# A change to a kernel

A Trainium2 kernel in raw Bass. Each change is traced through the code before it is run; then its result is given, and at the end why.

## The inputs

From the reference program:

~~~python
D_MODEL = 1024
BATCH = 1
SEQ = 512
DEPTH = 2
GRID_W = 64
CTX_LEN = 256
HEAD_DIM = 64
N_GROUPS = 4
GROUP_WIDTH = D_MODEL // N_GROUPS
MIX_WIDTH = N_GROUPS * GROUP_WIDTH
N_HEADS = GROUP_WIDTH // HEAD_DIM
N_KV_HEADS = N_HEADS // 2
KV_WIDTH = N_KV_HEADS * HEAD_DIM
WIN = 128
BLOCK = 128
NA_ROWS = 8
NA_COLS = 16
HGRN_CHUNK = 64
D_FF = 256 * ((8 * D_MODEL // 3 + 255) // 256)
CONV_W = 3
ROPE_BASE = 10000.0
ALPHA = (2 * DEPTH) ** 0.25
BETA = (8 * DEPTH) ** -0.25
EPS = 1e-6
IN_SPLIT = (GROUP_WIDTH, KV_WIDTH, KV_WIDTH,
            GROUP_WIDTH, KV_WIDTH, KV_WIDTH,
            GROUP_WIDTH, GROUP_WIDTH, GROUP_WIDTH, GROUP_WIDTH, GROUP_WIDTH,
            GROUP_WIDTH, GROUP_WIDTH, GROUP_WIDTH)
IN_WIDTH = sum(IN_SPLIT)
kernel_name = 'hybrid_parallel_groups_dit_block'
_drawn_inputs = setup_inputs
def setup_inputs(seed: int = 0) -> dict:
    key = jax.random.key(seed)
    ks = jax.random.split(key, 19)
    f32 = jnp.float32
    nrm = lambda k, shape, s: jax.random.normal(k, shape, f32) * s
    return {
        'x': nrm(ks[0], (BATCH, SEQ, D_MODEL), 1.0),
        'c': nrm(ks[1], (BATCH, D_MODEL), 1.0),
        'ctx': nrm(ks[2], (BATCH, CTX_LEN, D_MODEL), 1.0),
        'c_ctx': nrm(ks[3], (D_MODEL,), 1.0),
        'w_mod': nrm(ks[4], (DEPTH, D_MODEL, 6 * D_MODEL), 0.5 * D_MODEL ** -0.5),
        'b_mod': nrm(ks[5], (DEPTH, 6 * D_MODEL), 0.02),
        'w_in': nrm(ks[6], (DEPTH, D_MODEL, IN_WIDTH), D_MODEL ** -0.5),
        'w_out': nrm(ks[7], (DEPTH, MIX_WIDTH, D_MODEL), BETA * MIX_WIDTH ** -0.5),
        'ln_g': 1.0 + nrm(ks[8], (DEPTH, 2, D_MODEL), 0.02),
        'ln_b': nrm(ks[9], (DEPTH, 2, D_MODEL), 0.02),
        'attn_sink': nrm(ks[10], (DEPTH, N_HEADS), 1.0),
        'qk_norm': 1.0 + nrm(ks[11], (DEPTH, 2, HEAD_DIM), 0.02),
        'hgrn_lb_logits': nrm(ks[12], (2, DEPTH, GROUP_WIDTH), 1.0),
        'hgrn_onorm': 1.0 + nrm(ks[13], (DEPTH, GROUP_WIDTH), 0.02),
        'na_rpb': nrm(ks[14], (DEPTH, N_HEADS, 2 * NA_ROWS - 1, 2 * NA_COLS - 1), 0.1),
        'ffn_w_up': nrm(ks[15], (DEPTH, D_MODEL, 2 * D_FF), D_MODEL ** -0.5),
        'ffn_conv_w': nrm(ks[16], (DEPTH, CONV_W, 2 * D_FF), CONV_W ** -0.5),
        'ffn_conv_b': nrm(ks[17], (DEPTH, 2 * D_FF), 0.02),
        'ffn_w_down': nrm(ks[18], (DEPTH, D_FF, D_MODEL), BETA * D_FF ** -0.5),
    }
def setup_inputs(seed=0):
    import zlib
    import numpy as np
    out = dict(_drawn_inputs(seed))
    spreads = {}
    factors = {'ctx': 6.257,
     'c_ctx': 2.754,
     'b_mod': 5.721,
     'attn_sink': 64.0,
     'qk_norm': 8.0,
     'hgrn_lb_logits': 8.0,
     'hgrn_onorm': 47.695,
     'na_rpb': 64.0,
     'ffn_conv_b': 8.0}
    for name, (base, spread) in spreads.items():
        noise = np.random.default_rng([zlib.crc32(name.encode()), seed]).standard_normal(out[name].shape)
        drawn = base * np.exp(spread * noise) if base else spread * noise
        out[name] = jnp.asarray(drawn.astype(out[name].dtype))
    for name, factor in factors.items():
        out[name] = (out[name] * factor).astype(out[name].dtype)
    return out
~~~

## The kernel

This version passes the check below. Parts that the changes do not touch are left out, as marked.

~~~python
import concourse.bass as bass
from concourse import mybir
from contextlib import ExitStack
import math
D_MODEL, SEQ, CTX, DEPTH = 1024, 512, 256, 2
P = 128
KT = D_MODEL // P
TOK = SEQ + CTX
NLT, NCT = SEQ // P, CTX // P
NT = NLT + NCT
HEADS, HD = 4, 64
D_FF = 256 * ((8 * D_MODEL // 3 + 255) // 256)
FT = D_FF // P
# ... lines 14 to 17 left out
LEVELS = 7
# ... lines 19 to 34 left out
EARLY = 5
# ... lines 36 to 66 left out
    jobs, at = [], 0.0
# ... lines 68 to 74 left out
def weight_splits(l):
# ... lines 76 to 78 left out
    for key, _, at in jobs:
# ... lines 80 to 84 left out
    for at in own_slots:
        opening = max(jobs_at[at][0], jobs_at[at - 1][-1]) if at else -1
        behind[opening] = at + 1
    for at in range(own_slots[-1] + 2, len(order)):
        b, need = begin[at - 1], begin[at]
        for q in range(PIECES):
            i = b + 2 if order[at] == QD else b + 1 + (q // 2 if need >= b + 3 else 0)
# ... lines 92 to 98 stand in the diff
    for l in range(DEPTH):
        own, beside = mixer_jobs(l)
# ... lines 101 to 128 left out
        kind, l = key[:2]
# ... lines 130 to 141 left out
def hybrid_backbone(nc, weights, x, ctx_in, consts, masks, params, bias_d, ln_rows, kept, out):
# ... lines 143 to 150 left out
    def sem(name):
        return stack.enter_context(nc.semaphore(name))
    with stack:
        H = sb("H", NT * D_MODEL)
        X = sb("X", KT * TOK)
        U = sb("U", 21504)
        W = sb("W", 9984)
        WR = sb("WR", RING * SLOT)
        CN = sb("CN", 1024)
        MK = sb("MK", 2 * LEVELS * 64, u8)
        PR = sb("PR", 1312)
        MOD = sb("MOD", DEPTH * 96)
        SC = sb("SC", 104)
        ST = sb("ST", 4 * 32 + 64 + 64)
# ... lines 165 to 175 left out
        h3 = H[:, :].rearrange("p (t d) -> p t d", t=NT)
# ... lines 177 to 186 left out
        cq, ci = uview(0, 2, TOK), uview(1536, NT, 256)
# ... lines 188 to 202 left out
        lbl = PR[:, 464:472].rearrange("p (l e) -> p l e", l=DEPTH)
        qkn = PR[:, 472:728].rearrange("p (l w d) -> p l w d", l=DEPTH, w=2)
        onorm = PR[:, 728:1240].rearrange("p (l c) -> p l c", l=DEPTH)
        sinkv = PR[:, 1240:1248].rearrange("p (l h) -> p l h", l=DEPTH)
        scv = SC[:, 0:16].rearrange("p (k v) -> p k v", k=KT)
        lb4 = SC[:, 16:24].rearrange("p (l e) -> p l e", l=DEPTH)
        oml4 = SC[:, 24:32].rearrange("p (l e) -> p l e", l=DEPTH)
        lbt = SC[:, 32:48].rearrange("p (a e) -> p a e", a=4)
        cexp = SC[:, 48:64]
# ... lines 212 to 247 left out
        EX = [W[:, i * 1152:(i + 1) * 1152].rearrange("p (e t) -> p e t", e=9) for i in range(2)]
        QE = [W[:, 2304 + i * 1024:2304 + (i + 1) * 1024] for i in range(2)]
        QL = [q[:, P:].rearrange("p (m t) -> p m t", m=LEVELS) for q in QE]
        KE = [W[:, 4352 + i * 1024:4352 + (i + 1) * 1024].rearrange("p (e t) -> p e t", e=8) for i in range(2)]
        YB = [W[:, 6400 + i * 256:6400 + (i + 1) * 256] for i in range(2)]
        QK = [W[:, 6912 + i * 128:6912 + (i + 1) * 128] for i in range(4)]
        KB = [W[:, 7424 + i * 128:7424 + (i + 1) * 128] for i in range(4)]
        CB = [W[:, 7936 + i * 128:7936 + (i + 1) * 128] for i in range(2)]
        AT = [[W[:, 8192 + (2 * d + i) * 256:8192 + (2 * d + i + 1) * 256].rearrange("p (h t) -> p h t", h=2)
# ... lines 257 to 261 left out
        PT = [W[:, 3072 + i * 1536:3072 + (i + 1) * 1536] for i in range(2)]
        RB = [W[:, 6144 + i * 256:6144 + (i + 1) * 256] for i in range(2)]
        stat = ST[:, 0:128].rearrange("p (q s h) -> p q s h", q=4, s=8)
        lnp_of = lambda m: W[:, 1536:3584] if m % 2 else U[:, FT * TOK - 2048:FT * TOK]
# ... lines 266 to 271 left out
        bnb = ST[:, 0:96].rearrange("p (r c) -> p r c", r=6)
        ross = ST[:, 192:192 + 24]
        DEC = ST[:, 216:220]
        nsink = ST[:, 236:244].rearrange("p (l h) -> p l h", l=DEPTH)
        at = [W[:, 1536 + i * 768:1536 + (i + 1) * 768] for i in range(2)]
        vt = [W[:, 3072 + i * 768:3072 + (i + 1) * 768] for i in range(2)]
# ... lines 278 to 283 stand in the diff
        e_lb = sem("e_lb")
# ... lines 285 to 287 left out
        out_stored = sem("out_stored")
        dve_step = sem("dve_step")
# ... lines 290 to 333 left out
        lnr = sem("lnr")
# ... lines 335 to 341 stand in the diff
        kd_in = sem("kd_in")
        fine = sem("fine")
        atd = sem("atd")
        o_sum = sem("o_sum")
# ... lines 346 to 368 left out
        acc_sum = sem("acc_sum")
# ... lines 370 to 378 stand in the diff
        conv_done = sem("conv_done")
        gate_ready = sem("gate_ready")
        hid_ready = sem("hid_ready")
        zeroed = sem("zeroed")
# ... lines 383 to 437 left out
        units = []
# ... lines 439 to 454 left out
        beside, pieces_at = {}, {}
# ... lines 456 to 556 left out
        tiles_before = [sum(tiles(l) for l, _ in res[:m]) for m in range(5)]
# ... lines 558 to 597 left out
        splits = [weight_splits(l) for l in range(DEPTH)]
# ... lines 599 to 626 left out
        def unit_end(l):
            us = [u for u in units if u.l <= l]
# ... lines 629 to 642 left out
        def restored_by(m):
            return sum(restored[:m])
        def turned(u, hh):
            return bank(2 + 2 * (u.g % 2) + hh)[:, LEVELS * 64:LEVELS * 64 + 64]
        def later(a, u, w):
            return a.rearrange("p (n f t) -> p n f t", f=2, t=w)[:, :, 1 - u.d, :]
# ... lines 649 to 662 stand in the diff
                    sp.wait_ge(acc_sum, 2 * tiles_before[2 * key[1]])
# ... lines 664 to 671 stand in the diff
                place, count, _ = PLAN[SLOT_AT[key]]
# ... lines 673 to 687 left out
            def mod_sums(mac, out4):
                pe.wait_ge(mac_done, mac - (24 + EARLY - MOD_FIRST))
# ... lines 690 to 809 left out
            def project(l, j, piece):
                if piece == 0:
                    if j.freed:
                        pe.wait_ge(job_act, j.freed)
                    pe.wait_ge(in_low, pieces_to(l, j.order, PIECES - 1))
                    con = j.b if j.kind == "feat" else 2 * j.a >= NLT
                    if con:
                        pe.wait_ge(x_ctx, KT * (l + 1))
                    pe.wait_ge(xl_pool, POOL_K * (2 * l + 1 + con))
                    pe.wait_ge(xl_dve, (KT - POOL_K) * (2 * l + 1 + con))
                if j.kind == "tok":
                    i, ks = piece // 2, range(4 * (piece % 2), 4 * (piece % 2) + 4)
                else:
                    i, ks = 0, range(2 * piece, 2 * piece + 2)
                for k in ks:
                    for n, (wl, xl) in enumerate(((False, False), (True, False), (False, True))):
                        mm = job_product(j, i, k, wl, xl, start=(k == 0 and n == 0), stop=(k == KT - 1 and n == 2))
                if piece < PIECES - 1:
                    return
                mm.then_inc(job_sum, 1)
                for n in j.mods:
                    mod_columns(n)
                for q in j.turns:
                    pe.wait_ge(roped, q.r + 1)
                    if q.r >= 1:
                        pe.wait_ge(qk_in, q.r)
                    tb = bank(7)
                    r3 = rot[q.r % 2].rearrange("p (i c) -> p i c", i=2)
                    if q.slot in (QA, QB):
                        for g in range(2):
                            for i in range(2):
                                mm = pe.transpose(tb[:, g * 256 + i * P:g * 256 + (i + 1) * P],
                                                  r3[:, i, g * P:(g + 1) * P], ident)
                    else:
                        for i in range(2):
                            mm = pe.transpose(tb[:, i * P:(i + 1) * P], r3[:, i, 0:P], ident)
                    mm.then_inc(rot_tp, 1)
            def hgrn(l):
                us = units_of[l]
# ... lines 849 to 852 left out
                def score_maps(u):
                    par = u.g % 2
                    pe.wait_ge(qe, u.no + 1)
                    pe.wait_ge(zeroed, l + 2)
# ... lines 857 to 862 left out
                    mm.then_inc(maps, 1)
# ... lines 864 to 868 left out
                def outputs(u):
# ... lines 870 to 872 left out
                    if u.no >= 1:
# ... lines 874 to 880 stand in the diff
                            pe.wait_ge(s_new, prev.ns + 1)
                        pe.matmul(ob[:, P:P + 2], QK[u.g % 4], sel, start=True, stop=True)
# ... lines 883 to 888 left out
                        mm.then_inc(o_sum, 1)
# ... lines 890 to 892 left out
                for i in range(len(us) + 1):
                    if i < len(us):
                        u = us[i]
                        pe.wait_ge(ke, u.g + 1)
                        if i >= 2:
                            if us[i - 2].out:
                                pe.wait_ge(atd, us[i - 2].no + 1)
                            if us[i - 2].state:
                                pe.wait_ge(kd_in, us[i - 2].ns + 1)
                        if u.out:
# ... lines 903 to 911 stand in the diff
                pe.wait_ge(job_act, jobs_of[l][-1].after[0])
# ... lines 913 to 1081 left out
            def ffn_up(l):
                us = ups_of[l]
# ... lines 1084 to 1099 left out
            for l in range(DEPTH):
                if l > 0:
                    pe.wait_ge(acc_read, 2 * tiles_before[2 * l])
# ... lines 1103 to 1107 left out
                pe.wait_ge(acc_read, 2 * tiles_before[2 * l + 1])
# ... lines 1109 to 1111 left out
            pe.wait_ge(acc_read, 2 * tiles_before[2 * DEPTH])
        @block.scalar
        def _(act):
            steps = [0]
            def step(ins):
                steps[0] += 1
                ins.then_inc(act_step, 1)
# ... lines 1119 to 1126 stand in the diff
                    act.wait_ge(mod_sum, n - 3)
                act.activation(modrow[:, n % 4, :], mod_bank(n)[:, 0:256], ACT.Copy).then_inc(mod_copied, 1)
# ... lines 1129 to 1131 left out
            def high_weights(l, at, q):
                place, count, _ = PLAN[SLOT_AT["in", l, ORDERS[l][at], 0]]
                if q == 0:
                    act.wait_ge(w_arrived[place], 16 * count)
                    if at >= 2:
                        act.wait_ge(job_sum, last_sum[l, at - 2])
                    elif l > 0 and at == 1:
                        act.wait_ge(acc_sum, 2 * tiles_before[2 * l])
                    if ORDERS[l][at] == QD:
                        act.wait_ge(roped, rope_end(l) - 1)
                    if ORDERS[l][at] == KD:
                        act.wait_ge(roped, rope_end(l))
                        act.wait_ge(rot_tp, rope_end(l))
                act.activation(high_piece(l, at, q), raw_piece(WR, l, at, q), ACT.Copy).then_inc(in_high, 1)
# ... lines 1146 to 1189 left out
            def take_projections(l, js):
                dest = {QC: lambda a: cq[:, a, :], FCF: lambda a: cz[0][:, a, :], FCB: lambda a: cz[1][:, a, :],
                        QD: lambda a: qT["D"][:, a, :], KD: lambda a: kT["D"][:, a, :]}
                tok_dest = {IC: ci, GC: cg, VD: vv["D"]}
                for n_j, j in enumerate(js):
                    if j.kind == "mod":
                        copy_mod(MOD_FIRST + j.mac - 1)
                    else:
                        act.wait_ge(job_sum, j.sum)
                        ps3 = bank(j.bank).rearrange("p (i c) -> p i c", i=2)
                        if j.kind == "feat":
                            lo, hi = (0, SEQ) if j.b == 0 else (SEQ, TOK)
                            func, sc = {QC: (ACT.Silu, 1.0), FCF: (ACT.Exp, -1.0), FCB: (ACT.Exp, -1.0)}.get(
                                j.slot, (ACT.Copy, 1.0))
                            ins = act.activation(dest[j.slot](j.a)[:, lo:hi], bank(j.bank)[:, 0:hi - lo], func, scale=sc)
                        elif j.rope:
                            if j.slot in (KVA, KVB):
                                v = vv["A" if j.slot == KVA else "B"]
                                act.activation(v[:, 2 * j.a:2 * j.a + 2, :], ps3[:, :, P:], ACT.Copy)
                            if j.r >= 3:
                                act.wait_ge(roped, j.r - 2)
                            ins = act.activation(raw_of(j), bank(j.bank), ACT.Copy)
                        else:
                            ins = act.activation(tok_dest[j.slot][:, 2 * j.a:2 * j.a + 2, :], ps3,
                                                 ACT.Silu if j.slot == GC else ACT.Copy)
                        ins.then_inc(job_act, 1)
                    if js is own_of[l]:
                        if l == 0 and j.kind != "mod" and j.sum == 3:
                            for k in range(KT):
                                high_context(l, k)
# ... lines 1220 to 1225 stand in the diff
                        tb = bank(7)
                        cols = slice(q.a * 256, q.a * 256 + 256)
                        if q.slot in (QA, QB):
                            ins = act.activation(qT[grp][:, :, cols], tb.rearrange("p (g t) -> p g t", g=2), ACT.Copy)
                        else:
                            ins = act.activation(kT[grp][:, 0, cols], tb[:, 0:256], ACT.Copy)
                        ins.then_inc(qk_in, 1)
            def hgrn(l):
                us = units_of[l]
                act.preload_act_table_set("natural_log_exp_and_others")
                for i in range(-3, len(us)):
                    if 0 <= i + 3 < len(us):
# ... lines 1238 to 1244 stand in the diff
                        act.wait_ge(subs, u.g + 1)
                        if u.g >= 2:
# ... lines 1247 to 1252 stand in the diff
                        if u.out:
                            for m in range(ACT_LEVELS):
                                w = P >> m
                                for n in range(P // w):
                                    ref = n * w + w // 2 - 1 + u.d
                                    act.activation(E[:, 1 + m, n * w:(n + 1) * w], cb[:, n * w:(n + 1) * w], ACT.Abs,
                                                   bias=cb[:, ref:ref + 1], scale=-1.0)
                            step(act.activation(E[:, 1 + ACT_LEVELS:8, :], E[:, 1 + ACT_LEVELS:8, :], ACT.Abs))
                            act.activation(E[:, 0, :], cb, ACT.Exp)
# ... lines 1262 to 1268 stand in the diff
                        if u.out:
                            act.wait_ge(fine, u.no + 1)
# ... lines 1271 to 1310 left out
            def attention(l):
                au = atts_of[l]
                for i in range(len(au) + 2):
                    for c in chunks_at[l, i]:
# ... lines 1315 to 1317 left out
                        if c.kind == "p":
                            if c.a.r - au[0].r >= 2:
                                act.wait_ge(o_pv, c.a.r - 1)
                            dst = PT[c.a.r % 2][:, c.lo * P:c.hi * P]
                        elif c.kind == "scan":
                            dst = x3[:, 4 + c.a, c.lo * P:c.hi * P]
                        else:
                            if c.a.quad - au[0].quad >= 2:
                                act.wait_ge(o_norm, c.a.quad - 1)
                            dst = RB[c.a.quad % 2]
# ... lines 1328 to 1356 left out
            def gates(m):
# ... lines 1358 to 1362 left out
                if i == 0:
# ... lines 1364 to 1366 left out
                    act.dma_start(lnp_of(m), ln_rows[m].partition_broadcast(P)).then_inc(ln_in, 16)
                else:
                    act.wait_ge(up_sum, 2 * FT * (l + 1))
                for q in k_tiles[m][2 - i:]:
                    if q.i == 2 + i:
                        if i == 1:
                            act.wait_ge(hid_ready, FT * (l + 1))
                        if m == 3:
                            act.dma_start(lnp_of(m), ln_rows[m].partition_broadcast(P)).then_inc(ln_in, 16)
# ... lines 1376 to 1379 left out
                if i == 0:
                    act.wait_ge(*before_up(l))
                    for u in ups_of[l][:2]:
# ... lines 1383 to 1394 stand in the diff
            def ffn(l):
# ... lines 1396 to 1403 left out
                for n_u, u in enumerate(real):
                    jg = FT * l + u.j
                    dst = (at, vt)[u.half][jg % 2]
# ... lines 1407 to 1414 left out
                    act.activation(dst[:, 0:n], PS[u.pos][:, 0:n], ACT.Identity, bias=convp[:, l, 3, jj:jj + 1],
                                   scale=convp[:, l, 1, jj:jj + 1]).then_inc(base_ready, 1)
# ... lines 1417 to 1422 left out
            for l in range(DEPTH):
                modulate(2 * l)
                take_projections(l, own_of[l])
                hgrn(l)
                attention(l)
                gates(2 * l)
# ... lines 1429 to 1438 stand in the diff
            def mark(ins):
                steps[0] += 1
                ins.then_inc(dve_step, 1)
            def step(ins):
                mark(ins)
                dve.wait_ge(dve_step, steps[0])
            dve.wait_ge(consts_in, 32)
            dve.memset(cond.rearrange("p k c -> p (k c)"), 0.0).then_inc(zeroed, 1)
            dve.tensor_reduce(pick, ident.rearrange("p (j c) -> p c j", j=4)[:, 0:2, :], AX, ALU.add)
# ... lines 1448 to 1468 stand in the diff
            dve.memset(mhalf, -0.5).then_inc(halves, 1)
            def mod_macs(key, mac):
# ... lines 1471 to 1475 left out
                for k in range(KT):
# ... lines 1477 to 1484 left out
                    if k < KT - 1:
                        dve.wait_ge(dve_step, steps[0])
# ... lines 1487 to 1513 left out
            def modulate(m):
                l, j0, with_ctx = stages[m]
                scale = lambda k, v: mod3[:, l, j0 + 8 + k, v:v + 1]
# ... lines 1517 to 1594 left out
            def rotate(j):
# ... lines 1596 to 1605 left out
                if j.slot in (QB, KVB):
# ... lines 1607 to 1615 left out
                    dst = ro.rearrange("p (i h d) -> p i h d", i=2, d=HD)[:, :, 0:heads, :] if plain else src4
# ... lines 1617 to 1629 left out
                for i in range(2):
# ... lines 1631 to 1639 left out
                    for f in range(2):
                        ins = dve.tensor_tensor(b5[:, :, :, f, :], s5[:, :, :, 1 - f, :],
                                                t5[:, :, f, :].unsqueeze(1).broadcast_to([P, heads, 2, HD // 4]), ALU.mult)
                        mark(ins)
                dve.wait_ge(dve_step, steps[0])
                for i in range(2):
# ... lines 1646 to 1656 stand in the diff
                    for n in j.mods:
                        dve.wait_ge(mod_sum, n + 1)
                        mod_out(n // 24, n % 24, mod_bank(n)[:, 256:260])
                    if j.is_e:
                        forget(j)
                    if pending:
                        rotate(pending.pop())
                    if j.rope:
                        square_heads(j)
                        pending.append(j)
                    if j.slot == GC:
                        dve.wait_ge(job_act, j.after[0])
                        for i in range(2):
                            g = cg[:, 2 * j.a + i, :]
                            dve.tensor_tensor(g, g, onorm[:, l, :], ALU.mult)
                assert not pending
            def forget(j):
                lo, hi = (0, SEQ) if j.b == 0 else (SEQ, TOK)
# ... lines 1675 to 1678 left out
                step(dve.tensor_scalar(z, z, 1.0, None, ALU.add))
                step(dve.reciprocal(z, z))
                dve.tensor_scalar(z, z, oml4[:, j.l, e:e + 1], lb4[:, j.l, e:e + 1], ALU.mult,
# ... lines 1682 to 1688 stand in the diff
                    if 0 <= i + 2 < len(us):
                        u = us[i + 2]
                        E, cb, ln = EX[u.g % 2], CB[u.g % 2], YB[u.g % 2]
                        dve.wait_ge(lnr, u.g + 1)
                        if u.g >= 2:
                            dve.wait_ge(expd, u.g - 1)
                            dve.wait_ge(ke, u.g - 1)
# ... lines 1696 to 1701 stand in the diff
                        if not u.out:
                            scan.then_inc(subs, 1)
                        else:
                            step(scan)
# ... lines 1706 to 1713 left out
                    nxt = us[i + 1] if 0 <= i + 1 < len(us) and us[i + 1].out else None
                    cur = us[i] if 0 <= i < len(us) and us[i].out else None
                    if nxt:
# ... lines 1717 to 1725 stand in the diff
                        dve.wait_ge(expd, u.g + 1)
                        dve.wait_ge(yk, u.g + 1)
                        if u.g >= 2:
                            w = units[u.g - 2]
                            if w.out:
                                dve.wait_ge(maps, w.no + 1)
                            if w.state:
                                dve.wait_ge(kdt, w.ns + 1)
                        lo = 0 if u.out else 7
                        dve.tensor_tensor(KE[u.g % 2][:, lo:8, :], EX[u.g % 2][:, 1 + lo:9, :],
                                          KB[u.g % 4].unsqueeze(1).broadcast_to([P, 8 - lo, P]), ALU.mult).then_inc(ke, 1)
                    if cur:
                        u = cur
                        if u.no >= 2:
                            dve.wait_ge(o_sum, u.no - 1)
                        dve.wait_ge(maps, u.no + 1)
# ... lines 1742 to 1828 left out
            def attention(l):
# ... lines 1830 to 1878 left out
                for i in range(len(au) + 3):
# ... lines 1880 to 1892 left out
                    for c in chunks_at.get((l, i), []):
                        if c.eng == "dve":
# ... lines 1895 to 1897 left out
                            dve.tensor_copy(PT[c.a.r % 2][:, c.lo * P:c.hi * P],
                                            bank(4 + c.n % 3)[:, 0:(c.hi - c.lo) * P]).then_inc(pt_dve, 1)
# ... lines 1900 to 1905 left out
            def low_tile(m, q):
# ... lines 1907 to 1909 left out
                dve.tensor_tensor(low, (x3, g3)[i][:, q.k, 0:tiles(l) * P], high, ALU.subtract).then_inc(acts_low, 1)
            def residual(m):
                l, i = res[m]
                nt, tb = tiles(l), tiles_before[m]
                lnp = lnp_of(m)
                def centre(t):
                    step(dve.scalar_tensor_tensor(h3[:, t, :], h3[:, t, :], bnb[:, t, 12:13], lnp[:, 0:1024], ALU.subtract,
# ... lines 1917 to 1924 stand in the diff
                        low_tile(m, q)
                    for t in range(nt):
# ... lines 1927 to 1944 left out
                        b = bnb[:, t, :]
                        stats = dve.bn_stats(b[:, 6 * n:6 * n + 6], hs)
                        mark(stats)
                        if n == 1:
# ... lines 1949 to 1960 stand in the diff
                dve.wait_ge(x_low, KT * (l + 1))
                if has_ctx(l):
                    dve.wait_ge(xc_low, KT)
                mods = [u for u in ups_of[l] if u.kind == "mod"]
# ... lines 1965 to 2000 left out
        def _(pool):
            steps = [0]
            def step(ins):
                steps[0] += 1
                ins.then_inc(pool_step, 1)
                pool.wait_ge(pool_step, steps[0])
# ... lines 2007 to 2018 left out
            def hgrn(l):
                us = units_of[l]
# ... lines 2021 to 2033 left out
                for i in range(-3, len(us)):
                    if 0 <= i + 3 < len(us):
# ... lines 2036 to 2038 left out
                        pool.wait_ge(e_in, 8 * l + 4 * u.d + (2 if u.t < NLT else 0) + u.b + 1)
                        if u.g >= 2:
                            pool.wait_ge(subs, u.g - 1)
# ... lines 2042 to 2062 stand in the diff
                    head_roots(beside[l, i])
                n = 2 * tiles(l) * 2
                pool.wait_ge(ro_sq, 2 * (l + 1))
                step(pool.tensor_scalar(ross[:, 0:n], ross[:, 0:n], 1.0 / HD, EPS, ALU.mult, ALU.add))
# ... lines 2067 to 2069 left out
            def low_weights(l, at, q):
                pool.wait_ge(in_high, pieces_to(l, at, q))
                pool.tensor_tensor(raw_piece(WL, l, at, q), raw_piece(WR, l, at, q), high_piece(l, at, q),
                                   ALU.subtract).then_inc(in_low, 1)
# ... lines 2074 to 2087 left out
            def low_rows(m, q):
                pool.wait_ge(tile_high, 2 * q.q + 2)
                high, low = split_parts(q, tiles(res[m][0]))[1]
                pool.tensor_tensor(low, rows_of(q), high, ALU.subtract).then_inc(rows_low, 1)
            def layer_norm(m):
# ... lines 2093 to 2097 left out
                    for u in ups_of[l][:2]:
                        low_part(u)
# ... lines 2100 to 2112 stand in the diff
                                   ALU.subtract).then_inc(w_low, 1)
            def restore(m, t):
# ... lines 2115 to 2188 left out
def kernel(x, c, ctx, c_ctx, w_mod, b_mod, w_in, w_out, ln_g, ln_b, attn_sink, qk_norm, hgrn_lb_logits,
# ... lines 2190 to 2193 left out
    A = np.asarray
# ... lines 2195 to 2199 left out
    for n, (kind, l, i, g) in enumerate(STREAM):
        if kind == "up":
            w = w_up[l].reshape(KT, P, 2, FT, P)[:, :, :, i, :].transpose(1, 0, 2, 3)
        elif kind in ("mod", "in"):
# ... lines 2204 to 2216 left out
    lbl = per(A(hgrn_lb_logits)).transpose(0, 2, 1, 3)
    params = np.concatenate([q.reshape(P, -1) for q in (
        cv, per(A(b_mod)), per(conv), lbl, every(A(qk_norm)), every(A(hgrn_onorm)), every(A(attn_sink)),
        np.stack([per(A(ln_g).reshape(2 * DEPTH, D_MODEL)), per(A(ln_b).reshape(2 * DEPTH, D_MODEL))], 2))], 1)
# ... lines 2221 to 2240 left out
~~~

## The check

Each version is built for the chip and then run in the instruction-level simulator with its race detector on. The run must end, and the outputs must be finite and agree with the reference within bounds. A version can fail by a data race, a semaphore race, a deadlock, NaN or inf, wrong values, a read of memory that it has not written, or a refusal by the build. The simulator fills memory that was never written with NaN and refuses most reads of bytes that still belong to an earlier tile. The race detector takes semaphore waits and drains, with what follows from them, as order. Queue order serves between TensorE's matmuls and transposes, except in the row-tile case below; on another engine it does not order a compute instruction's write after an earlier compute instruction's read, whatever the distance. It also counts as data races, when nothing orders them, two engines on one PSUM bank and 32-partition quadrant, reads included; two matmuls from different row tiles of one tiling mode into one bank and quadrant; and two Pool instructions in which different Q7 cores both read or both write the same 16 partitions, the cores being counted from each operand's start partition. A wait on an engine's compute instruction covers its earlier compute instructions. Most reads of SBUF or PSUM bytes last written under another tensor's name are refused, padding included.

## Change 1, to the kernel above

~~~diff
--- before.py
+++ after.py
@@ -92,7 +92,7 @@
             late.setdefault(i, []).append((at, q))
     return behind, late
 def mods_behind(j):
-    return int(0 < j <= 24 - EARLY)
+    return int(1 < j <= 25 - EARLY)
 def uses():
     u = [("mod", 0, i, 0) for i in MOD_ORDER]
     u.insert(MOD_FIRST // 2, ("in", 0, ORDERS[0][0], 0))
@@ -278,6 +278,8 @@
         sl = [W[:, 4608 + i * 768:4608 + (i + 1) * 768] for i in range(2)]
         w_arrived = [sem(f"w_arrived{r}") for r in range(RING + 1 + ENTRANCE)]
         consts_in = sem("consts_in")
+        tables_in = sem("tables_in")
+        lb_shifted = sem("lb_shifted")
         masks_in = sem("masks_in")
         h_in = sem("h_in")
         sc_ready = sem("sc_ready")
@@ -335,7 +337,7 @@
         subs = sem("subs")
         expd = sem("expd")
         qe = sem("qe")
-        qk_made = sem("qk_made")
+        q_state = sem("q_state")
         ke = sem("ke")
         maps = sem("maps")
         kdt = sem("kdt")
@@ -370,9 +372,6 @@
         acc_read = sem("acc_read")
         bn_ready = sem("bn_ready")
         rstd_ready = sem("rstd_ready")
-        third_normed = sem("third_normed")
-        third_scaled = sem("third_scaled")
-        third_done = sem("third_done")
         ln_done = sem("ln_done")
         up_sum = sem("up_sum")
         base_ready = sem("base_ready")
@@ -649,14 +648,16 @@
         block = stack.enter_context(nc.Block())
         @block.sync
         def _(sp):
-            for dst, src in ((PR[:, 0:1312], params), (CN[:, :], consts)):
-                sp.dma_start(dst, src).then_inc(consts_in, 16)
+            sp.dma_start(PR[:, 0:112], params[:, 0:112]).then_inc(consts_in, 16)
+            sp.dma_start(CN[:, 0:P], consts[:, 0:P]).then_inc(consts_in, 16)
             sp.dma_start(h3[:, 0:NLT, :], x.rearrange("(t p) d -> p t d", p=P)).then_inc(h_in, 16)
             for n, key in enumerate(STREAM):
                 place, count, before = PLAN[n]
                 if before is not None:
                     sp.wait_ge(*release[STREAM[before]])
                 if n == MOD_FIRST + 2:
+                    sp.dma_start(PR[:, 112:1312], params[:, 112:1312]).then_inc(tables_in, 16)
+                    sp.dma_start(CN[:, P:1024], consts[:, P:1024]).then_inc(tables_in, 16)
                     sp.dma_start(W[:, 0:2 * LEVELS * 64], masks).then_inc(masks_in, 16)
                     sp.dma_start(h3[:, NLT:NT, :], ctx_in.rearrange("(t p) d -> p t d", p=P)).then_inc(h_in, 16)
                 if place == 0 and key[0] == "in" and key[1] > 0 and STREAM[before][1] < key[1]:
@@ -664,8 +665,8 @@
                 half = key[0] == "down" and key[3] == DN_GROUPS - 1 and FT % KDN
                 cols = (FT % KDN) * 512 if half else SLOT
                 sp.dma_start(places[place][:, 0:cols], weights[n, :, 0:cols]).then_inc(w_arrived[place], 16)
-            sp.wait_ge(third_done, 1)
-            sp.dma_start(out[2 * P:3 * P, :], h3[:, 2, :]).then_inc(out_stored, 16)
+            sp.wait_ge(ln_done, tiles_before[3] + NLT)
+            sp.dma_start(out[3 * P:4 * P, 0:512], h3[:, 3, 0:512]).then_inc(out_stored, 16)
         @block.tensor
         def _(pe):
             def slot(key):
@@ -874,7 +875,7 @@
                         pe.wait_ge(o_out, u.no)
                     if u.out:
                         ob = bank(6)
-                        pe.wait_ge(qk_made, u.no + 1)
+                        pe.wait_ge(q_state, u.no + 1)
                         pe.wait_ge(atd, u.no + 1)
                         if u.step >= 1:
                             prev = [w for w in us if w.d == u.d and w.b == u.b and w.step == u.step - 1][0]
@@ -903,9 +904,13 @@
                             score_maps(u)
                         if u.state:
                             turn_keys(u)
+                    here = pieces_at[l, i]
+                    ahead = int(1 <= i < len(us) and len(here) >= 2)
+                    for j, q in here[:ahead]:
+                        project(l, j, q)
                     if i >= 1:
                         outputs(us[i - 1])
-                    for j, q in pieces_at[l, i]:
+                    for j, q in here[ahead:]:
                         project(l, j, q)
             def attention(l):
                 au = atts_of[l]
@@ -1119,8 +1124,6 @@
                 act.wait_ge(act_step, steps[0])
             act.wait_ge(consts_in, 32)
             act.activation(SC[:, 0:16], cvec, ACT.Silu).then_inc(sc_ready, 1)
-            act.wait_ge(dve_step, 2)
-            act.activation(cexp[:, 8:16], cexp[:, 0:8], ACT.Exp).then_inc(e_lb, 1)
             def copy_mod(n):
                 act.wait_ge(mod_prod, n + 1)
                 if n >= 4:
@@ -1220,6 +1223,9 @@
                         if n_j in splits[l][0]:
                             for q in range(PIECES):
                                 high_weights(l, splits[l][0][n_j], q)
+                        if l == 0 and j.kind != "mod" and j.sum == 4:
+                            act.wait_ge(lb_shifted, 1)
+                            act.activation(cexp[:, 8:16], cexp[:, 0:8], ACT.Exp).then_inc(e_lb, 1)
                     for q in j.turns:
                         act.wait_ge(rot_tp, q.r + 1)
                         grp = "A" if q.slot in (QA, KVA) else "B"
@@ -1238,7 +1244,12 @@
                         u = us[i + 3]
                         act.wait_ge(yk, u.g + 1)
                         act.activation(YB[u.g % 2], YB[u.g % 2], ACT.Ln).then_inc(lnr, 1)
-                    take_projections(l, beside.get((l, i - 1), []))
+                    if i == -2:
+                        for at, q in splits[l][1].get(-1, []):
+                            high_weights(l, at, q)
+                        take_projections(l, beside[l, -2])
+                    elif i >= 0:
+                        take_projections(l, beside[l, i - 1])
                     if 0 <= i + 2 < len(us):
                         u = us[i + 2]
                         last = (P - 1, 0)[u.d]
@@ -1247,6 +1258,7 @@
                             act.wait_ge(ke, u.g - 1)
                         if u.g >= 2 and units[u.g - 2].out:
                             act.wait_ge(qe, units[u.g - 2].no + 1)
+                            act.wait_ge(q_state, units[u.g - 2].no + 1)
                         if u.ns >= 4:
                             act.wait_ge(s_new, u.ns - 3)
                         E, cb = EX[u.g % 2], CB[u.g % 2]
@@ -1262,7 +1274,7 @@
                             act.activation(E[:, 1:8, :], E[:, 1:8, :], ACT.Exp, scale=-1.0)
                         act.activation(DEC[:, u.g % 4:u.g % 4 + 1], cb[:, last:last + 1], ACT.Exp)
                         act.activation(E[:, 8, :], cb, ACT.Exp, bias=cb[:, last:last + 1], scale=-1.0).then_inc(expd, 1)
-                    for at, q in splits[l][1].get(i, []):
+                    for at, q in splits[l][1].get(i, []) if i >= 0 else []:
                         high_weights(l, at, q)
                     if i >= 0:
                         u = us[i]
@@ -1383,12 +1395,12 @@
                         high_part(u)
                 for t in range(tiles(l)):
                     b = bnb[:, t, :]
-                    if m < 3 or t == 2:
+                    if m < 3:
                         act.wait_ge(rstd_ready, tiles_before[m] + t + 1)
                         step(act.activation(b[:, 15:16], b[:, 12:13], ACT.Copy, scale=b[:, 14:15]))
                         step(act.activation(b[:, 15:16], b[:, 15:16], ACT.Copy, scale=-1.0))
                         act.activation(h3[:, t, :], h3[:, t, :], ACT.Identity, bias=b[:, 15:16],
-                                       scale=b[:, 14:15]).then_inc(ln_done if m < 3 else third_normed, 1)
+                                       scale=b[:, 14:15]).then_inc(ln_done, 1)
                         if m == 1 and t < NLT:
                             act.wait_ge(ln_done, tiles_before[m] + t + 1)
                             act.dma_start(kept[t * P:(t + 1) * P, :], h3[:, t, :]).then_inc(h_kept, 16)
@@ -1429,10 +1441,12 @@
                 modulate(2 * l + 1)
                 ffn(l)
                 gates(2 * l + 1)
-            for n, t in enumerate((0, 1, 3)):
-                act.wait_ge(ln_done, tiles_before[3] + n + 1)
+            for t in range(NLT - 1):
+                act.wait_ge(ln_done, tiles_before[3] + t + 1)
                 act.dma_start(out[t * P:(t + 1) * P, :], h3[:, t, :]).then_inc(out_stored, 16)
-            act.wait_ge(out_stored, 16 * NLT)
+            act.wait_ge(ln_done, tiles_before[3] + NLT + 1)
+            act.dma_start(out[3 * P:4 * P, 512:1024], h3[:, 3, 512:1024]).then_inc(out_stored, 16)
+            act.wait_ge(out_stored, 16 * (NLT + 1))
         @block.vector
         def _(dve):
             steps = [0]
@@ -1448,21 +1462,8 @@
             dve.wait_ge(sc_ready, 1)
             dve.wait_ge(zeroed, 1)
             dve.tensor_copy(cond[:, :, 0:2], scv).then_inc(cond_ready, 1)
-            step(dve.tensor_tensor(lbt[:, 0, :], lbl[:, 0, :], lbl[:, 1, :], ALU.max))
-            step(dve.tensor_tensor(cexp[:, 0:8].rearrange("p (l e) -> p l e", l=2), lbl,
-                                   lbt[:, 0:1, :].broadcast_to([P, 2, 4]), ALU.subtract))
-            dve.wait_ge(e_lb, 1)
-            e2 = cexp[:, 8:16].rearrange("p (l e) -> p l e", l=2)
-            step(dve.tensor_tensor(lbt[:, 1, :], e2[:, 0, :], e2[:, 1, :], ALU.add))
-            step(dve.reciprocal(lbt[:, 1, :], lbt[:, 1, :]))
-            step(dve.tensor_tensor(e2, e2, lbt[:, 1:2, :].broadcast_to([P, 2, 4]), ALU.mult))
-            step(dve.tensor_tensor(lb4[:, 0, :], e2[:, 0, :], e2[:, 0, :], ALU.subtract))
-            step(dve.tensor_tensor(lbt[:, 2, :], e2[:, 0, :], e2[:, 1, :], ALU.add))
-            step(dve.tensor_tensor(lb4[:, 1, :], lbt[:, 2, :], e2[:, 0, :], ALU.subtract))
-            step(dve.tensor_scalar(oml4, lb4, -1.0, 1.0, ALU.mult, ALU.add))
             dve.memset(ones, 1.0)
             dve.memset(zcol, 0.0)
-            dve.tensor_scalar(nsink, sinkv, -1.0, None, ALU.mult)
             step(dve.memset(sel, 0.0))
             dve.memset(sel[0:64, 0:1], 1.0)
             step(dve.memset(sel[64:P, 1:2], 1.0))
@@ -1646,11 +1647,28 @@
                     o = ro[:, i * 256:i * 256 + heads * HD]
                     ins = dve.tensor_tensor(o, o, rb[i][:, 0:heads * HD], ALU.add)
                 ins.then_inc(roped, 1)
+            def lower_bounds():
+                dve.wait_ge(tables_in, 32)
+                dve.tensor_scalar(nsink, sinkv, -1.0, None, ALU.mult)
+                step(dve.tensor_tensor(lbt[:, 0, :], lbl[:, 0, :], lbl[:, 1, :], ALU.max))
+                dve.tensor_tensor(cexp[:, 0:8].rearrange("p (l e) -> p l e", l=2), lbl,
+                                  lbt[:, 0:1, :].broadcast_to([P, 2, 4]), ALU.subtract).then_inc(lb_shifted, 1)
+                dve.wait_ge(e_lb, 1)
+                e2 = cexp[:, 8:16].rearrange("p (l e) -> p l e", l=2)
+                step(dve.tensor_tensor(lbt[:, 1, :], e2[:, 0, :], e2[:, 1, :], ALU.add))
+                step(dve.reciprocal(lbt[:, 1, :], lbt[:, 1, :]))
+                step(dve.tensor_tensor(e2, e2, lbt[:, 1:2, :].broadcast_to([P, 2, 4]), ALU.mult))
+                step(dve.tensor_tensor(lb4[:, 0, :], e2[:, 0, :], e2[:, 0, :], ALU.subtract))
+                step(dve.tensor_tensor(lbt[:, 2, :], e2[:, 0, :], e2[:, 1, :], ALU.add))
+                step(dve.tensor_tensor(lb4[:, 1, :], lbt[:, 2, :], e2[:, 0, :], ALU.subtract))
+                step(dve.tensor_scalar(oml4, lb4, -1.0, 1.0, ALU.mult, ALU.add))
             def project(l):
                 pending = []
+                dve.memset(W[:, 8192:9728], 0.0).then_inc(zeroed, 1)
                 if l == 0:
                     dve.wait_ge(masks_in, 16)
                     step(dve.tensor_copy(MK[:, :], W[:, 0:2 * LEVELS * 64]))
+                    lower_bounds()
                 for j in own_of[l]:
                     if j.kind == "mod":
                         continue
@@ -1682,7 +1700,6 @@
                                   ALU.add).then_inc(e_in, 1)
             def hgrn(l):
                 us = units_of[l]
-                dve.memset(W[:, 8192:9728], 0.0).then_inc(zeroed, 1)
                 dve.wait_ge(zeroed, l + 2)
                 waiting = []
                 for i in range(-2, len(us) + 1):
@@ -1696,6 +1713,7 @@
                             dve.wait_ge(subs, u.g)
                             if units[u.g - 2].out:
                                 dve.wait_ge(qe, units[u.g - 2].no + 1)
+                                dve.wait_ge(q_state, units[u.g - 2].no + 1)
                         r = slice(None, None, 1 - 2 * u.d)
                         scan = dve.tensor_tensor_scan(cb[:, r], ln[:, 0:P][:, r], ln[:, P:2 * P][:, r], 0.0,
                                                       ALU.add, ALU.add)
@@ -1717,9 +1735,9 @@
                         u = nxt
                         dve.wait_ge(expd, u.g + 1)
                         if u.no >= 2:
-                            dve.wait_ge(o_sum, u.no - 1)
-                        dve.tensor_tensor(QE[u.g % 2].rearrange("p (e t) -> p e t", e=8), EX[u.g % 2][:, 0:8, :],
-                                          cq[:, u.b, u.t * P:(u.t + 1) * P].unsqueeze(1).broadcast_to([P, 8, P]),
+                            dve.wait_ge(maps, u.no - 1)
+                        dve.tensor_tensor(QL[u.g % 2], EX[u.g % 2][:, 1:8, :],
+                                          cq[:, u.b, u.t * P:(u.t + 1) * P].unsqueeze(1).broadcast_to([P, LEVELS, P]),
                                           ALU.mult).then_inc(qe, 1)
                     if 0 <= i + 1 < len(us):
                         u = us[i + 1]
@@ -1917,8 +1935,10 @@
                                                   ALU.mult))
                 def normalise(t):
                     dve.wait_ge(rstd_ready, tb + t + 1)
-                    dve.scalar_tensor_tensor(h3[:, t, :], h3[:, t, :], bnb[:, t, 14:15], lnp[:, 1024:2048], ALU.mult,
-                                             ALU.add).then_inc(ln_done, 1)
+                    for lo in ((0, 512) if t == NLT - 1 else (0,)):
+                        hi = lo + 512 if t == NLT - 1 else 1024
+                        dve.scalar_tensor_tensor(h3[:, t, lo:hi], h3[:, t, lo:hi], bnb[:, t, 14:15], lnp[:, 1024 + lo:1024 + hi],
+                                                 ALU.mult, ALU.add).then_inc(ln_done, 1)
                 ahead = len(k_tiles[m]) // 2 + 4
                 for n in range(2):
                     for q in k_tiles[m][2 - i:ahead] if n == 0 else k_tiles[m][ahead:]:
@@ -1949,12 +1969,11 @@
                             dve.wait_ge(dve_step, steps[0])
                             step(dve.bn_aggr(b[:, 12:14], b[:, 0:12]))
                             dve.tensor_scalar(b[:, 14:15], b[:, 13:14], EPS, None, ALU.add).then_inc(bn_ready, 1)
-                            if m == 3 and t % 2 == 0:
-                                centre(t // 2)
-                            elif m == 3:
-                                normalise(t // 2)
+                            if m == 3:
+                                if t >= 1:
+                                    normalise(t - 1)
+                                centre(t)
                 if m == 3:
-                    centre(3)
                     normalise(3)
             def ffn(l):
                 segs = ((0, SEQ), (SEQ, TOK)) if has_ctx(l) else ((0, SEQ),)
@@ -2042,21 +2061,25 @@
                         if u.g >= 4:
                             pool.wait_ge(ke, u.g - 3)
                             if units[u.g - 4].out:
-                                pool.wait_ge(qk_made, units[u.g - 4].no + 1)
+                                pool.wait_ge(q_state, units[u.g - 4].no + 1)
                         pool.tensor_scalar(y[:, 0:P], f, 2.0 ** -60, None, ALU.max)
                         step(pool.tensor_scalar(y[:, P:2 * P], f, 2.0 ** -60, 2.0 ** 60, ALU.min, ALU.mult))
                         pool.tensor_scalar(y[:, P:2 * P], y[:, P:2 * P], 2.0 ** -63, None, ALU.max)
                         pool.tensor_scalar(KB[u.g % 4], f, -1.0, 1.0, ALU.mult, ALU.add).then_inc(yk, 1)
+                    for at, q in splits[l][1].get(-1 if i == -2 else i - 1, []) if i else []:
+                        low_weights(l, at, q)
                     if 0 <= i + 1 < len(us):
                         u = us[i + 1]
                         if u.out:
                             pool.wait_ge(yk, u.g + 1)
                             if u.g >= 4 and units[u.g - 4].out:
                                 pool.wait_ge(o_sum, units[u.g - 4].no + 1)
-                            pool.tensor_tensor(QK[u.g % 4], cq[:, u.b, u.t * P:(u.t + 1) * P], KB[u.g % 4],
-                                               ALU.mult).then_inc(qk_made, 1)
-                    for at, q in splits[l][1].get(i - 1, []):
-                        low_weights(l, at, q)
+                            pool.tensor_tensor(QK[u.g % 4], cq[:, u.b, u.t * P:(u.t + 1) * P], KB[u.g % 4], ALU.mult)
+                            pool.wait_ge(expd, u.g + 1)
+                            if u.no >= 2:
+                                pool.wait_ge(o_sum, u.no - 1)
+                            pool.tensor_tensor(QE[u.g % 2][:, 0:P], EX[u.g % 2][:, 0, :],
+                                               cq[:, u.b, u.t * P:(u.t + 1) * P], ALU.mult).then_inc(q_state, 1)
                     head_roots(beside.get((l, i - 2), []))
                 assert max(splits[l][1]) < len(us) - 1, splits[l][1]
                 for i in (len(us) - 2, len(us) - 1):
@@ -2100,13 +2123,7 @@
                 for t in range(nt):
                     b = bnb[:, t, :]
                     pool.wait_ge(bn_ready, tb + t + 1)
-                    if m == 3 and t == 3:
-                        pool.wait_ge(third_normed, 1)
-                        pool.tensor_tensor(h3[:, 2, :], h3[:, 2, :], lnp_of(m)[:, 0:1024], ALU.mult).then_inc(third_scaled, 1)
                     pool.tensor_tensor(b[:, 14:15], b[:, 14:15], mhalf[:, 0:1], ALU.pow).then_inc(rstd_ready, 1)
-                if m == 3:
-                    pool.wait_ge(third_scaled, 1)
-                    pool.tensor_tensor(h3[:, 2, :], h3[:, 2, :], lnp_of(m)[:, 1024:2048], ALU.add).then_inc(third_done, 1)
             def low_part(u):
                 pool.wait_ge(w_high, u.c + 1)
                 pool.tensor_tensor(ws5[:, u.c % 2, 1], half_slot(u), ws5[:, u.c % 2, 0],
~~~

### Trace

1. The diff, hunk by hunk.
- `mods_behind` moves 19 mod jobs from j=1..19 to j=2..20.
- New `tables_in` and `lb_shifted`; `q_state` replaces `qk_made`; the `third_*` semaphores go.
- sync: PR and CN are loaded in two parts, and tile 3 is stored by halves.
- PE: `outputs` waits `q_state`; one projection piece may precede it.
- ACT: the lower-bound Exp moves after own job 4; the final norm loses tile 2; the -1 split and the -2 projections move to i=-2; a `q_state` wait precedes writing EX.
- DVE: lower bounds and the AT memset move into `project`; it writes only QL; tile 3 normalises by halves.
- Pool: it writes QE[:,0:P] and performs low weights earlier; the tile 2 work goes.

2. PR split. The params order is cv 16 columns, then b_mod 96, so 0:112 holds cond and bias. Convolution rows are 2*4*44=352, giving 112:464, and `lbl` starts at 464. CN[:,0:P] is consistent with the 128-wide `ident`, which `pick` reduces. Two DMAs take `consts_in` to 32, the value awaited. Two more take `tables_in` to 32, awaited by `lower_bounds` before `sinkv` and `lbl`. ACT obtains the order through `lb_shifted`. Rotation on DVE follows that wait. Any Pool or PE users of later columns would stand in omitted lines. No early reader is printed.

3. Lower-bound chain. Does each read follow its producer? The maximum is a `step`; the subtract raises `lb_shifted`; ACT waits 1, runs Exp and raises `e_lb`; DVE waits 1. Each later operation is a `step`, including the one making `oml4`. The nsink write precedes these waits. Values match the old ones.

4. Can `e_lb` close a cycle? DVE stops in `lower_bounds` before any `rotate`, `forget` or `mod_out` of `project`. ACT must finish jobs 1 to 4. A fourth rope job (r=3) would wait `roped` 1, and an early entry of `j.turns` would wait on DVE also. The order table is omitted. `high_context` after job 3 shows that context jobs come later, and DVE's context part lies in modulate, before project. Nothing printed puts a DVE project result ahead of job 4. Mod copies wait `mod_prod` and `mod_sum`, raised by PE. This remains a risk, not a shown fault.

5. The memset. `W[:,8192:9728]` is now cleared at project start. `zeroed` still reads 1, then l+2, so waits in `hgrn` and `score_maps` keep their meaning. The mask load uses W columns 0:896, disjoint. Whether rope scratch or a mod product lies in 8192:9728 is not printed. For l=1, the ffn views shown end at 6144 and modulate separates the layers. No clash is demonstrated.

6. QE ownership. DVE writes QL, columns 128:1024, from EX rows 1:8, seven levels, matching `[P, LEVELS, P]`. Pool writes columns 0:128 from EX row 0; the shapes are [P,128] in SBUF, legal for Pool. For no=2, DVE waits `maps` 1, so unit 0's scores have read QL. Pool waits `o_sum` 1, so unit 0's output has read the state columns. `q_state` rises on the second Pool write and a wait on it covers the QK write before it. PE waits no+1.

7. EX reuse. ACT for g=2 waits `qe` 1 and new `q_state` 1; DVE's writer waits the same pair. Pool's read of EX row 0 is therefore finished. For KB, Pool at g=4 waits `q_state` 1 after its own use in unit 0. The counts are by `units[...].no`, which skips non-output units, and run across layers. This closes.

8. Pool's new `expd` wait: does it cycle? At Pool trip i=5 it needs expd for us[6], made in ACT trip 4. ACT trip 4 needs yk for us[7], made in Pool trip 4, and subs for us[6], made in DVE trip 4. Pool's low weights for split 4 now precede the wait, and ACT trip 4 issues those high weights after expd. The first trip that needs expd is i=-1, us[0], made by ACT at -2. The last output unit is likewise made one ACT trip earlier. None points back.

9. Opening splits. ACT i=-2: Ln of us[1], then split -1, then projections -2. Pool i=-2 gives yk us[1], then low weights -1. Both orders agree. Pool i=0 skips -1, i=1 takes 0, so each is taken once. ACT i=-1 takes nothing, and i=0 takes beside -1. Split -1 comes from b=-2: its `at-2` slot is the last own slot, so its `job_sum` does not need the projections moved behind it. PE's loop begins at 0 and uses `pieces_at[l, i]` there; earlier pieces stand in omitted lines.

10. PE's `ahead` piece. At i=1 with two pieces, one goes before outputs(us[0]). It may wait `freed` or `in_low`. The low weights for trip i come from Pool trip at most i, and high ones from ACT trip i-1 before its unit tail. Those wait for outputs of us[i-2] or earlier, done in PE trip i-1. Slices `[:ahead]` and `[ahead:]` keep piece order, hence the accumulation start. ACT's tail is partly omitted; no cycle appears. Matmul banks do not change.

11. Final norm. At m=3: centre(0); normalise(0), centre(1); and so on to normalise(3). Each centre is a `step`, and each normalise waits `rstd_ready`. Increments beyond base are 1, 2, 3, then 4 and 5 for the halves. ACT stores on 1, 2, 3 and 5; sync stores columns 0:512 on 4. While DVE writes 512:1024 the sync DMA reads the other half. Stores number five, so 80 is reached and awaited as 16*(NLT+1). ACT's tile 2 work and Pool's are both gone, so nothing scales twice. Gain and bias slices are 0:1024 and 1024+lo:1024+hi.

12. Mod shift. Nineteen jobs remain; ACT, PE and plan all derive from the same function. The count of own jobs is omitted.

13. Weighing: the riskiest new access is Pool's read of EX row 0 with its QE write, closed by the paired `q_state` waits and `o_sum`. The residual doubts are a cycle through `e_lb` and the early memset, neither supported by printed lines. The forecast is a pass.

Verdict before the run: it passes the check (chance of passing: 75 in 100).

### Result

The version passed the check. It also gave the right result on a Trainium2 chip.

## Why change 1 passed

A near version deadlocked:

~~~text
DeadlockException: Deadlock detected!
simulate(): machine quiescent with 22 timeline(s) still parked — deadlock:
  core 0 I-13395: parked on SemWait { wait: SyncWait { sync_type: semaphore, id: 148, ant_name: Some("acts_low"), wait_mode: sem_ge_imm, wait_value: Some(103), wait_reg: None }, receive_overhead_ns: 12 }
  core 0 I-17184: parked on SemWait { wait: SyncWait { sync_type: semaphore, id: 150, ant_name: Some("tile_used"), wait_mode: sem_ge_imm, wait_value: Some(77), wait_reg: None }, receive_overhead_ns: 4 }
[cut]
~~~

From that version to this one (the hunks that bear on the fault; 8 others are left out):

~~~diff
--- before.py
+++ after.py
@@ -1962,9 +1970,9 @@
                             step(dve.bn_aggr(b[:, 12:14], b[:, 0:12]))
                             dve.tensor_scalar(b[:, 14:15], b[:, 13:14], EPS, None, ALU.add).then_inc(bn_ready, 1)
-                        elif m == 3 and t >= 1:
-                            centre(t - 1)
-                            normalise(t - 1)
+                            if m == 3:
+                                if t >= 1:
+                                    normalise(t - 1)
+                                centre(t)
                 if m == 3:
-                    centre(3)
                     normalise(3)
             def ffn(l):
~~~

The place most easily broken is the final normalisation on DVE. In `residual`, `for n in range(2)` encloses `for t in range(nt)`. The first pass takes `bn_stats` of one half of each tile, and only the second raises `bn_ready`. Pool raises `rstd_ready` after `pool.wait_ge(bn_ready, tb + t + 1)`, and `normalise` waits for it. The passing code puts `normalise(t - 1)` and `centre(t)` inside `if n == 1`, after tile t's `bn_ready`, so the earlier tile's statistics always precede the wait.

The near version had `elif m == 3 and t >= 1:`, which runs when n is 0. At t = 1, DVE calls `normalise(0)` and waits for `rstd_ready` at tb + 1. That needs a `bn_ready` which DVE itself would raise only in pass 1. DVE stops, so `low_tile` for `k_tiles[m][ahead:]` never runs and `acts_low` stays short. The message shows parked waits on `acts_low` 103 and `tile_used` 77, likely downstream of DVE; its printed part does not name the `rstd_ready` wait. The deciding rule comes from the code: an in-order engine cannot wait for a result that depends on its own later instruction.

Eight other differing hunks are left out, so the comparison does not isolate this one, but the printed loop alone makes the stop certain once DVE reaches it.

The trace in hindsight. The forecast was right. Step 11 decided the relevant place: its order, centre(0), then normalise(0) and centre(1), its counts 4 and 5 for the halves, and five stores giving 80 all recount correctly. It did not say that n is the outer loop and that `bn_ready` rises only when n is 1, the fact that keeps the order free of a cycle. Step 13 put the main risk on Pool's EX row 0 instead. Steps 2, 4, 5, 9, 10 and 12 rested partly on left-out lines. The pass settles, for the simulator, the `e_lb` cycle, the early memset and the early table readers; the correct chip run adds the result there.

To carry over. When a normalisation that waits for another engine's statistic is moved within a two-pass loop, check which pass raises the semaphore feeding that statistic, and that the waiting engine issues the raise before its own wait.
